# A change to a kernel

A Trainium2 kernel in raw Bass. Each change is traced through the code before it is run; then its result is given, and at the end why.

## The inputs

From the reference program:

~~~python
D_MODEL = 1024
BATCH = 1
SEQ = 256
DEPTH = 2
GRID_W = 64
CTX_LEN = 256
N_MIXERS = 3
MIX_CONV = 0
MIX_ATTN = 1
MIX_MLSTM = 2
NORM_EPS = 1e-6
FFN_HIDDEN = 2816
CONV_WIDTH = 3
ATTN_HEAD_DIM = 128
ATTN_Q_HEADS = D_MODEL // ATTN_HEAD_DIM
ATTN_KV_HEADS = 2
ATTN_GROUP = ATTN_Q_HEADS // ATTN_KV_HEADS
ATTN_Q_DIM = ATTN_Q_HEADS * ATTN_HEAD_DIM
ATTN_KV_DIM = ATTN_KV_HEADS * ATTN_HEAD_DIM
ATTN_QKV_DIM = ATTN_Q_DIM + 2 * ATTN_KV_DIM
Q_BLOCK = 128
ROPE_THETA = 10000.0
MLSTM_HEADS = 4
MLSTM_DV = D_MODEL // MLSTM_HEADS
MLSTM_DK = MLSTM_DV // 2
MLSTM_CHUNK = 64
MLSTM_KD = MLSTM_HEADS * MLSTM_DK
MLSTM_N_GATES = 4 * MLSTM_HEADS
MLSTM_KVG_DIM = MLSTM_KD + D_MODEL + MLSTM_N_GATES
MLSTM_IN_DIM = MLSTM_KVG_DIM + MLSTM_KD + D_MODEL
N_MEM = 256
D_MIX = D_MODEL
SB_HEADS = 8
SB_HEAD_DIM = (D_MIX // 2) // SB_HEADS
SB_WIDTH = SB_HEADS * SB_HEAD_DIM
SB_BLOCK = 128
RET_HEADS = 4
RET_HEAD_DIM = (D_MIX // 2) // RET_HEADS
RET_WIDTH = RET_HEADS * RET_HEAD_DIM
def setup_inputs(seed=0):
    out = dict(first_inputs(seed))
    for name, value in second_inputs(seed + 1).items():
        if name != "x":
            out[name + "_2"] = value
    return out
def setup_inputs(seed=0):
    import zlib
    import numpy as np
    out = dict(_drawn_inputs(seed))
    spreads = {}
    factors = {'attn_q_g': 6.551,
     'attn_k_g': 6.704,
     'mix_norm_2': 3.548,
     'sb_norm_2': 4.801,
     'ret_norm_2': 5.603,
     'xa_norm_2': 8.0,
     'mem_norm_2': 7.642,
     'peer_norm_2': 8.139,
     'final_norm_2': 32.161}
    for name, (base, spread) in spreads.items():
        noise = np.random.default_rng([zlib.crc32(name.encode()), seed]).standard_normal(out[name].shape)
        drawn = base * np.exp(spread * noise) if base else spread * noise
        out[name] = jnp.asarray(drawn.astype(out[name].dtype))
    for name, factor in factors.items():
        out[name] = (out[name] * factor).astype(out[name].dtype)
    return out
~~~

## The kernel

This version passes the check below. Parts that the changes do not touch are left out, as marked.

~~~python
from contextlib import ExitStack, contextmanager
import numpy as np
P = 128
D = 1024
KD = D // P
TOK = 256
F = 2816
# ... lines 8 to 15 stand in the diff
UNIT = 1024
UNITS_1 = 4 * (2 * KF + 2 * KD * 2) + 24 + 8 + 12 + 8
UNITS_ROUTED = 28 + 8 + 8 + 16 + 8 + 16 + 4
UNITS_2 = UNITS_ROUTED + 2 * 128
UNITS = UNITS_1 + 2 * UNITS_2
HALF = KF // 2
# ... lines 22 to 27 left out
PH, PK, NK = 8, 16, 128
SPAN = 384
CTX, LAT = slice(0, TOK), slice(TOK, 2 * TOK)
ROUTING, SPREAD, TRIP = NK // 4, 4, 12
GROUPS = TOK // SPREAD
TRIPS, TRIP_GROUPS = (NK - ROUTING) // TRIP, TRIP * 2 // 3
SPREAD_BEHIND = (1, 2, 3, 4, 6, 7, 8, 9)
PAIRS = NK // 2
# ... lines 36 to 42 stand in the diff
CONST_COLS = P * len(CONSTS) + 1
MIX_CONSTS = ["ones64", "tri", "causal"]
MIX_COLS = P * len(MIX_CONSTS) + 2 * TOK + RH * SPAN
V_MODB, V_NORMG, V_CONVK, V_QG, V_KG, V_C = 0, 288, 384, 408, 409, 410
VEC_COLS = 426
LAYER_VECS = 40
# ... lines 49 to 57 left out
class Tally:
    def __init__(self, name):
        self.name, self.n, self.loops = name, 0, []
    def at(self, n):
        value = n
        for reg, per in self.loops:
            value = reg * per + value
        return value
    def next(self, k=1):
        self.n += k
        return self.at(self.n)
    def value(self, ahead=0):
        return self.at(self.n + ahead)
# ... lines 71 to 85 left out
def two_blocks(nc, io):
# ... lines 87 to 91 left out
    with ctx:
        def sb(name, cols, dt=f32):
            return ctx.enter_context(nc.sbuf_tensor(name, [P, cols], dt))
        sems = {}
        def sem(name):
            sems[name] = ctx.enter_context(nc.semaphore(name))
            return sems[name]
# ... lines 99 to 101 left out
        low = sb("low", SLOTS * UNIT, f32r)
        picked = sb("picked", 2 * TOK)[:, :].rearrange("p (a t) -> p a t", a=2)
        gates_of = sb("gates_of", TOK, f32r)[:, :]
        consts = sb("consts", CONST_COLS)
# ... lines 106 to 112 stand in the diff
        heads = sb("heads", 48)
        head_roots, head_inverse = heads[:, 0:24], heads[:, 24:48]
        cond = sb("cond", 16)
        region = raw_at + (nc.sbuf_base - raw_at + 255) // 256 * 256
# ... lines 117 to 120 left out
            def take(self, name, cols, dt=f32, **dims):
                start, self.at = self.at, self.at + cols
                assert self.at <= self.end, (name, self.at - self.end)
                tile = nc.alloc_sbuf_tensor_at(name, [P, cols], dt, offset=region + 4 * start)[:, :]
                if dims:
                    (k, n), = dims.items()
                    tile = tile.rearrange(f"p ({k} t) -> p {k} t", **{k: n})
                return tile
# ... lines 129 to 135 left out
        def arena(first=0):
            return Area(arena_at + first, arena_cols - first)
# ... lines 138 to 142 left out
        x1 = area.take("x1", KD * 512, k=KD)
        h1 = area.take("h1", KD * 512, k=KD)
        squares1 = h1
# ... lines 146 to 153 left out
        mod = area.take("mod", 288)
        gain = area.take("gain", 96)
        late_junk = area.take("late_junk", UNIT)
        vecs = area.take("vecs", VEC_COLS)
# ... lines 158 to 160 left out
        up3_hi = arena(up_at + AHEAD).take("up3_hi", HALF * TOK, f32r, k=HALF)
        up3_lo = arena(up_at + HALF * 512 + AHEAD).take("up3_lo", HALF * TOK, f32r, k=HALF)
        conv_in = arena(up_at + HALF * 512).take("conv_in", KD * 512, k=KD)
        conv_out = h1
# ... lines 165 to 170 stand in the diff
        av = area.take("av", 4 * 256, c=4)
        area.at += AHEAD
        ao_hi = area.take("ao_hi", QH * TOK, f32r, k=QH)
        ao_lo = area.take("ao_lo", QH * TOK, f32r, k=QH)
# ... lines 175 to 216 left out
        sums = area.take("sums", 16 * PK * PK)
# ... lines 218 to 239 left out
        cond_rows = Area(0, HOT).take("cond_rows", 2 * D, s=2)
        cond_row = Area(acts_at, ACTS).take("cond_row", 2 * D)[0:1, :]
        ones_row = picked[0:1, 0, 0:P]
# ... lines 243 to 259 left out
        after = P * len(MIX_CONSTS)
        cos_r, sin_r = tables_m[:, after:after + TOK], tables_m[:, after + TOK:after + 2 * TOK]
        decay = tables_m[:, after + 2 * TOK:MIX_COLS]
        eps = consts[:, CONST_COLS - 1:CONST_COLS]
        ident, ones = const("ident"), const("ones")
        ps_pairs = [ctx.enter_context(nc.psum_tensor(f"bank{n}", [P, 1024], f32)) for n in range(4)]
        ps = [ps_pairs[n // 2][:, n % 2 * 512:(n % 2 + 1) * 512] for n in range(8)]
        sum_row = late_junk[0:1, 0:512]
# ... lines 268 to 285 left out
        def mod_col(layer, sub, kind, tile, stream, n=1):
            c = ((layer * 9 + sub * 3 + kind) * KD + tile) * 2 + stream
            return mod[:, c:c + n]
        def gain_col(layer, sub, tile, stream):
            c = ((layer * 3 + sub) * KD + tile) * 2 + stream
            return gain[:, c:c + 1]
# ... lines 292 to 298 stand in the diff
            "mod_used_pe",
            "mod_used_dve",
            "late_full0", "late_full1",
            "late_used",
            "high_ready",
            "low_ready",
            "split",
# ... lines 306 to 312 stand in the diff
            "gate_ready",
            "activated",
            "product_ready",
            "residual_added",
# ... lines 317 to 329 left out
        ]:
            sem(name)
        S = sems
# ... lines 333 to 336 left out
        def _(sp):
            unit = Tally("unit_used")
            def issue(src, cols=UNIT):
                n = unit.n
                if n >= SLOTS:
                    sp.wait_ge(S["low_ready"], unit.value(1 - SLOTS))
                sp.dma_start(raw[:, n % SLOTS * UNIT:n % SLOTS * UNIT + cols], src).then_inc(raw_full[n % SLOTS], 16)
                unit.next()
            def stream(src, count, first=0):
# ... lines 346 to 356 left out
            def stream_down(src, half):
                with repeat(sp, KD // 4, [unit], {"unit_used": 8}) as i:
                    for o in range(4):
# ... lines 360 to 383 stand in the diff
            for n in range(4):
                if n == 1:
                    stream(io["conv_in"], 24)
# ... lines 387 to 395 left out
            for layer in range(LAYERS):
# ... lines 397 to 406 left out
                def acts_load(pair, slot, stored=1):
                    if stored:
                        sp.wait_ge(S[f"spilled{slot}"], spilled[slot].next(16 * stored))
                    sp.dma_start(acts_in[:, 2 * slot:2 * slot + 2, :], acts_dram[pair]).then_inc(S[f"acts_back{slot}"], 16)
# ... lines 411 to 414 left out
                sp.wait_ge(S["weighted"], weighted.next(2))
# ... lines 416 to 421 left out
                sp.wait_ge(S["weighted"], weighted.next(NK - 6))
# ... lines 423 to 425 left out
            sp.wait_ge(S["left_ready"], 1)
            sp.wait_ge(S["right_ready"], 1)
            sp.dma_start(io["out"][0], rows_out[:, 0, :]).then_inc(S["out_stored"], 16)
            for half, ready in enumerate(("left_ready", "right_ready")):
                sp.wait_ge(S[ready], 2)
                sp.dma_start(io["out"][1][:, half * 512:(half + 1) * 512], rows_out[:, 1, half * 512:(half + 1) * 512])\
                    .then_inc(S["out_stored"], 16)
            sp.wait_ge(S["out_stored"], 48)
        @block.gpsimd
        def _(pool):
            T = tallies()
            all_t = list(T.values())
            def low_part(slot):
                col = slice(slot * UNIT, (slot + 1) * UNIT)
                pool.wait_ge(S["high_ready"], T["high_ready"].next())
                pool.tensor_tensor(low[:, col], raw[:, col], high[:, col].bitcast(f32), ALU.subtract)\
                    .then_inc(S["low_ready"], 1)
            def low_parts(units):
# ... lines 444 to 449 stand in the diff
                for slot in range(SLOTS):
                    low_part(slot)
                low_parts(UNITS_H - SLOTS)
# ... lines 453 to 459 left out
        def _(pe):
            T = tallies()
            all_t = list(T.values())
            unit = T["unit_used"]
            def take():
                slot = unit.n % SLOTS
                pe.wait_ge(S["low_ready"], unit.next())
                return [part[:, slot * UNIT:(slot + 1) * UNIT] for part in (high, low)]
# ... lines 468 to 499 left out
            def wait(name, k=1):
                pe.wait_ge(S[name], T[name].next(k))
            def stay_busy(n, bank):
                for _ in range(n):
                    pe.matmul(ps[bank][:, P:2 * P], ident, ones, start=True, stop=True)
            def norm_sums(sq, cols, gathered=True, alone=True):
                def add(k):
# ... lines 507 to 510 left out
                if gathered:
                    wait("gathered")
# ... lines 513 to 516 left out
                for k in ((KD - 1,) if gathered else range(KD)):
                    wait("squared")
                    mm = add(k)
                mm.then_inc(S["summed"], 1)
            def norm_scale(cols, alone=True, late=False):
                if alone and not late:
                    stay_busy(*FILL_INVERSE)
                wait("inverted")
# ... lines 525 to 527 left out
                mm.then_inc(S["scale_ready"], 1)
                if alone:
                    stay_busy(*((2, 6) if late else FILL_TILE[cols.stop - cols.start]))
# ... lines 531 to 542 stand in the diff
                        pe.matmul(banks[n], a[0], b[0], start=(k == 0), stop=False)
                        pe.matmul(banks[n], a[1], b[0], start=False, stop=False)
                    wait("split")
                    for n in range(len(outs)):
                        a, b = parts(n, k)
                        pe.matmul(banks[n], a[0], b[1], start=False, stop=False)
                T["normed"].next(per_tile * (KD - KD // 2))
                for n in range(len(outs)):
                    for k in range(KD // 2, KD):
                        if n == 0:
                            wait("split")
# ... lines 554 to 560 stand in the diff
                    wait("product_ready")
                    project(ps[f % 2][:, 0:t], rhs)
# ... lines 563 to 569 stand in the diff
                    for f in range(4):
                        tile(f)
                for f in range(n % 4):
                    tile(f)
            def down_tiles(cols):
                def hidden_tile(k):
                    if k in (0, HALF - 1):
                        pe.wait_ge(S["product_ready"], T["product_ready"].value(2 - (k == 0)))
                t = cols.stop - cols.start
                rhs = pair(up_hi, up_lo) if t == 512 else pair(up3_hi, up3_lo)
                def tile(o, ready=None):
                    wait("residual_added")
                    for k0, nk in DOWN:
                        project(ps[4 + o % 2][:, 0:t], rhs, nk, k0, HALF, ready)
                for o in range(4):
                    tile(o, None if o else hidden_tile)
                with repeat(pe, KD // 4 - 1, all_t, {"unit_used": 8, "residual_added": 4}):
                    for o in range(4):
                        tile(o)
            def first_tiles(rhs, banks):
                w, done = {}, {0: 0, 1: 0}
                def part(o, n=KD):
                    if o not in w:
                        w[o] = take()
                    tiles = range(done[o], min(done[o] + n, KD))
# ... lines 595 to 609 left out
            def project_couple(outs, rhs, ready, woven=False):
                w = [take() for _ in outs]
                def tiles(n, ks):
# ... lines 613 to 654 left out
            def softmax_heads(items, score, scored, v, n_out, keys, begun, begin, banks_free=None):
# ... lines 656 to 661 left out
                def weigh_values(n):
                    h = items[n][0]
                    wait("flip_copied")
                    if n >= 2:
                        wait("split")
# ... lines 667 to 673 left out
                for n in range(count + 3):
# ... lines 675 to 679 left out
                        pe.wait_ge(S["evacuated"], banks_free)
                    if 2 <= n < count + 2:
                        flip(n - 2)
# ... lines 683 to 690 stand in the diff
                    mm = pe.matmul(ps[2 + 2 * s + half][:, :], ones_row, cond_row[:, col:col + 512], start=True, stop=True)
                mm.then_inc(S["cond_spread"], 1)
# ... lines 693 to 708 stand in the diff
                    down_tiles(cols)
# ... lines 710 to 731 stand in the diff
                if k < 2:
                    pe.wait_ge(S["product_ready"], T["product_ready"].value(1 + k))
                if k >= 4:
# ... lines 735 to 756 left out
            def turn(bank, by, part):
# ... lines 758 to 1045 left out
        def _(act):
            T = tallies()
            all_t = list(T.values())
            def wait(name, k=1):
                act.wait_ge(S[name], T[name].next(k))
            def refill():
                n = T["unit_used"].n - 1
                slot, value = n % SLOTS, 16 * (n // SLOTS + 2)
                for reg, per in T["unit_used"].loops:
                    assert per % SLOTS == 0
                    value = reg * (per // SLOTS * 16) + value
                act.wait_ge(raw_full[slot], value)
# ... lines 1058 to 1065 left out
            def square(x, sq, k, cols, first=None):
                out = first if first is not None and k == 0 else sq[:, k, cols]
                act.activation(out, x[:, k, cols], ACT.Square).then_inc(S["squared"], 1)
# ... lines 1069 to 1071 left out
            def residual_squares(x, sq, cols, units, table=True, gained=None):
                if table:
                    act.preload_act_table_set("sqrt_and_others")
                for o in range(KD):
# ... lines 1076 to 1078 left out
                    act.wait_ge(S["residual_added"], T["residual_added"].value(2))
                    if gained:
                        hi, gain_at = gained
                        act.activation(hi[:, o, :], x[:, o, :], ACT.Copy, scale=gain_at(o))                            .then_inc(S["normed"], 1)
                    square(x, sq, o, cols, ps[7][:, TOK:2 * TOK] if sq is squares2 else None)
                    used(first)
            def roots(cols):
# ... lines 1086 to 1094 stand in the diff
                        act.activation(out, h1[:, k, cols], ACT.Identity,
                                       bias=mod_col(layer, sub, 0, k, stream)).then_inc(S["normed"], 1)
            def high_of(hi, whole, used_behind):
                for k in range(KD):
                    wait("scaled")
                    act.activation(hi[:, k, :], whole(k), ACT.Copy).then_inc(S["normed"], 1)
# ... lines 1101 to 1104 left out
            def late_load(slot, pair):
                act.wait_ge(S["late_used"], T["late_used"].value(1))
                act.dma_start(late_raw[:, slot * 2 * UNIT:(slot + 1) * 2 * UNIT], io["mod_late"][pair])\
                    .then_inc(S[f"late_full{slot}"], 16)
            def activate_tiles(n, func, t, late=None, last=False):
                def tile(f, pair):
                    wait("unit_used")
                    wait("product_ready")
# ... lines 1113 to 1124 left out
            def to_sbuf(outs, func=ACT.Copy, first=0):
                for u, out in enumerate(outs, first):
                    wait("unit_used")
                    act.activation(by_halves(out), unpaired(ps[u % 4][:, 0:out.shape[-1]]), func).then_inc(S["evacuated"], 1)
                    refill()
            def rows_to_sbuf(outs, units, bank=0):
                used(units)
                for s, out in enumerate(outs):
                    act.activation(out, ps[bank + s][:, 0:out.shape[-1]], ACT.Copy).then_inc(S["evacuated"], 1)
            def softmax_heads(items, scale, keys, out, n_out, ahead=None):
# ... lines 1135 to 1138 left out
                def result(n):
                    wait("pv_ready")
                    act.activation(out(*items[n]), ps[4 + n % 2][:, 0:n_out * P].rearrange("p (o t) -> p o t", o=n_out),
                                   ACT.Copy).then_inc(S["o_copied"], 1)
                def exponentials(n):
                    wait("max_ready")
                    act.activation(exps(n, keys), score_bank(n)[:, 0:keys], ACT.Exp,
                                   bias=stats[:, 2 + n % 2:3 + n % 2], scale=scale(n),
                                   accum_out=stats[:, 4 + n % 2:5 + n % 2]).then_inc(S["exp_ready"], 1)
# ... lines 1148 to 1151 left out
                for n in range(count + 3):
                    if n >= 3:
                        result(n - 3)
                    if 2 <= n < count + 2:
# ... lines 1156 to 1183 stand in the diff
                activate_tiles(HALF, ACT.Silu, cols.stop - cols.start, late[1])
                residual_squares(x, sq, cols if x is x1 else slice(0, TOK), 2, gained=gained)
            def ffn(layer, sub, cols, streams, *more):
# ... lines 1187 to 1193 stand in the diff
            used(8)
            residual_squares(x1, squares1, both, 1)
            ffn(0, 2, both, two, (2 * HALF + KD, 3 * HALF + KD))
            ffn(1, 0, both, two, (4 * HALF + KD, None))
            roots(both)
            shift(1, 1, two)
            def heads_to_sbuf(parts, first):
                for u, (out, squared) in enumerate(parts):
# ... lines 1202 to 1204 left out
                    act.activation(by_halves(squared), bank, ACT.Square).then_inc(S["evacuated"], 1)
# ... lines 1206 to 1217 left out
            def values():
                used(1)
                for s in range(4):
                    act.activation(av[:, s, :], ps[2 + s][:, 0:KVH * HD], ACT.Copy).then_inc(S["evacuated"], 1)
# ... lines 1222 to 1228 left out
            for layer in range(LAYERS):
# ... lines 1230 to 1377 left out
                def keep_spread(g, first):
                    wait("spread")
                    sums = ps_pairs[1 + g % 2][:, :].rearrange("p (q n a) -> p a n q", q=SPREAD, a=2)
# ... lines 1381 to 1409 left out
                for b in range(4):
                    T["residual_added"].next()
                    act.wait_ge(S["residual_added"], T["residual_added"].value(2))
                    for k in (2 * b, 2 * b + 1):
                        act.activation(h2_hi[:, k, :], x2[:, k, :], ACT.Copy,
                                       scale=vecs2[:, LAYER_VECS + k:LAYER_VECS + k + 1])\
# ... lines 1416 to 1418 left out
            def row_root(s):
                wait("row_biased")
                act.wait_ge(S["row_squared"], 2 * s + 2)
                act.activation(row_roots[:, s:s + 1], row_parts[:, 2 * s + 1:2 * s + 2], ACT.Sqrt, bias=row_bias[:, s:s + 1],
                               scale=1.0 / D).then_inc(S["row_rooted"], 1)
# ... lines 1424 to 1436 left out
        def _(dve):
            T = tallies()
            all_t = list(T.values())
            def wait(name, k=1):
                dve.wait_ge(S[name], T[name].next(k))
            def mark(ins):
                ins.then_inc(S["dve_step"], 1)
                T["dve_step"].next()
            def settle():
                dve.wait_ge(S["dve_step"], T["dve_step"].value())
            def hold():
                dve.memset(idle[:, 13:14], 0.0)
# ... lines 1449 to 1463 stand in the diff
                                                 op0=ALU.mult, op1=ALU.mult).then_inc(S[done], 1)
                    if split and k >= 1:
                        split(k - 1)
                if split:
                    split(KD - 1)
            def gather(sq, k, cols, part=None):
                wait("squared")
# ... lines 1471 to 1475 left out
                if k == KD - 2:
                    settle()
                    dve.memset(idle[:, 11:12], 0.0).then_inc(S["gathered"], 1)
            def lower(lo, whole, hi):
                return dve.tensor_tensor(lo, whole, hi.bitcast(f32), ALU.subtract)
            def low_parts(units):
                for _ in range(units):
                    slot = T["high_ready"].n % SLOTS
                    col = slice(slot * UNIT, (slot + 1) * UNIT)
                    wait("high_ready")
                    lower(low[:, col], raw[:, col], high[:, col]).then_inc(S["low_ready"], 1)
# ... lines 1487 to 1497 left out
                        dve.tensor_tensor(by_halves(conv_in[:, j, :]), a, b, ALU.mult).then_inc(S["product_ready"], 1)
# ... lines 1499 to 1512 left out
            def add_tile(o, j, layer, sub, streams, x=x1, banks=ps[4:6]):
                for n, (c, stream) in enumerate(streams):
                    col = ((layer * 9 + sub * 3 + 2) * KD) * 2 + stream
# ... lines 1516 to 1562 left out
            def late_sum(slot, u, stream):
                dve.wait_ge(S["late_used"], T["late_used"].next())
                dve.tensor_tensor_reduce(out=late_junk,
                                         in0=late_raw[:, (2 * slot + u) * UNIT:(2 * slot + u + 1) * UNIT], in1=cond_rows[:, stream, :],
                                         scale=1.0, scalar=0.0, op0=ALU.mult, op1=ALU.add,
                                         accum_out=mod_sums[:, 0, 2 * u + stream:2 * u + stream + 1])\
# ... lines 1569 to 1580 left out
            def add_gained(parts, first, begun=ps[4:6]):
                for o in range(KD):
# ... lines 1583 to 1586 left out
                    dve.tensor_copy(by_halves(x2[:, o, :]), total).then_inc(S["residual_added"], 1)
                    wait("normed")
                    dve.scalar_tensor_tensor(out=by_halves(parts[1][:, o, :]), in0=total,
                                             scalar=layer_vecs[:, first + o:first + o + 1],
                                             in1=by_halves(parts[0][:, o, :].bitcast(f32)), op0=ALU.mult, op1=ALU.subtract)\
                        .then_inc(S["split"], 1)
# ... lines 1593 to 1596 left out
            def softmax_heads(count, scale, keys, parts, n_out, low_behind=None):
# ... lines 1598 to 1603 left out
                def lower_result(n):
                    wait("o_copied")
                    hi, lo = parts(n)
                    lower(lo, ps[4 + n % 2][:, 0:n_out * P].rearrange("p (o t) -> p o t", o=n_out), hi)\
                        .then_inc(S["split"], 1)
# ... lines 1609 to 1614 left out
                for n in range(count + 3):
# ... lines 1616 to 1618 left out
                        normalise(n - 1)
                    if n == low_behind:
                        low_parts(1)
# ... lines 1622 to 1664 stand in the diff
                                              scalar=1.0, in1=vecs[:, V_NORMG + c:V_NORMG + c + 2 * KD],
                                              op0=ALU.add, op1=ALU.mult))
                settle()
                dve.memset(idle[:, 12:13], 0.0).then_inc(S["vectors_ready"], 1)
# ... lines 1669 to 1672 left out
            both = slice(0, 512)
            two, one = [(CTX, 1), (LAT, 0)], [(LAT, 0)]
            def modulated(layer, sub, cols, streams, **first):
                def split(k):
                    for c, stream in streams:
                        wait("normed")
                        hi, lo = (h1_hi[:, k, c], h1_lo[:, k, c]) if len(streams) == 2 else (h3_hi[:, k, :], h3_lo[:, k, :])
# ... lines 1680 to 1686 stand in the diff
            def own_residual(k):
                T["residual_added"].next(k)
                dve.wait_ge(S["residual_added"], T["residual_added"].value(2))
            def ffn(layer, sub, cols, streams, late=(None, None), *more, then=None, **first):
                modulated(layer, sub, cols, streams, **first)
                for half in range(2):
                    product_tiles(HALF, cols.stop - cols.start, late=late[half])
                    if half == 0:
                        halve_gate(layer, sub)
                        if late[half] == 4 * HALF + KD:
                            add_down_late(layer, sub, streams)
                        else:
                            add_down(layer, sub, streams)
                    else:
# ... lines 1701 to 1707 stand in the diff
            taps = lambda k, w: vecs[:, V_CONVK + w * KD + k:V_CONVK + w * KD + k + 1]
            dst = lambda k: conv_out[:, k, :].rearrange("p (s t) -> p s t", s=2)
            src = lambda k: conv_in[:, k, :].rearrange("p (s t) -> p s t", s=2)
# ... lines 1711 to 2177 left out
def constant_columns():
# ... lines 2179 to 2188 left out
    half, turn = 32, np.zeros((P, P))
# ... lines 2190 to 2205 left out
        for col, s0, q0, n in ((0, 0, 0, TOK), (TOK, P, P, P)):
# ... lines 2207 to 2217 left out
def row_units(w, cols):
    w = paired(w, cols)
    k = UNIT // cols
    n = w.shape[-1] // cols
# ... lines 2222 to 2228 stand in the diff
    return v.reshape(-1, P).T
def features(x):
    return np.ascontiguousarray(x.T.reshape(KD, P, -1).transpose(1, 0, 2))
def kernel(**inputs):
# ... lines 2233 to 2236 left out
    w13 = a["ffn_w13"].reshape(4, D, 2, KF, P).transpose(0, 1, 3, 2, 4).reshape(4, D, 2 * F)
# ... lines 2238 to 2250 left out
    vecs = np.concatenate([
# ... lines 2252 to 2255 left out
    early, late = mod_units(a["mod_w"])
# ... lines 2257 to 2290 left out
    feeds, io = {}, {}
    for name, array in arrays.items():
        array = np.ascontiguousarray(array)
        feeds[f"in_{name}"] = array
        io[name] = nc.dram_tensor(f"in_{name}", array.shape, mybir.dt.from_np(array.dtype), kind="ExternalInput").ap()
    io["out"] = nc.dram_tensor("out", (2, P, D), mybir.dt.float32, kind="ExternalOutput").ap()
# ... lines 2297 to 2299 left out
~~~

## The check

Each version is built for the chip and then run in the instruction-level simulator with its race detector on. The run must end, and the outputs must be finite and agree with the reference within bounds. A version can fail by a data race, a semaphore race, a deadlock, NaN or inf, wrong values, a read of memory that it has not written, or a refusal by the build. The simulator fills memory that was never written with NaN and refuses most reads of bytes that still belong to an earlier tile.

## Change 1, to the kernel above

~~~diff
--- before.py
+++ after.py
@@ -8,8 +8,11 @@
 KF = F // P
 SLOTS = 4
 MOD_UNITS = 144
-MOD_TILE = [3, 0, 4, 5, 1, 6, 2, 7]
-MOD_BY_PE, MOD_BY_DVE = (1, 4, 6), (0, 2, 3, 5, 7)
+MOD_TILE = [3, 0, 4, 5, 6, 1, 7, 2, 0, 3, 1, 4, 2, 5, 6, 7]
+MOD_BY_PE, MOD_BY_DVE = (1, 5, 7, 9, 11, 13, 14, 15), (0, 2, 3, 4, 6, 8, 10, 12)
+MOD_AHEAD = 4
+MOD_BANK = 16
+FIRST_TURNS = [(0, (0, 1)), (1, (0, 1)), (0, (2, 3)), (1, (2, 3)), (2, (0, 1, 2, 3)), (3, (0, 1, 2, 3))]
 EARLY = 2 * KD
 LATE_PAIRS = (MOD_UNITS - EARLY) // 2
 JUNK = 5
@@ -36,7 +39,6 @@
 UNITS_POOL = UNITS_ROUTED + NK - (SLOTS - 1)
 FILL_SQUARES, FILL_INVERSE = {512: (5, 7), 256: (2, 7)}, (3, 7)
 FILL_TILE = {512: (8, 6), 256: (4, 6)}
-FILL_FIRST = 5
 HIDDEN = -1e30
 UNITS_H = 28
 CONSTS = ["ident", "ones", "iota", "zeros"]
@@ -106,7 +108,7 @@
         vecs2 = sb("vecs2", VEC2_COLS)
         layer_vecs = sb("layer_vecs", LAYER_VECS)
         stats = sb("stats", 64)
-        mod_sums = sb("mod_sums", 4 * len(MOD_BY_DVE))[:, :].rearrange("p (b n) -> p b n", b=2)
+        mod_sums = sb("mod_sums", 20)[:, :].rearrange("p (b n) -> p b n", b=2)
         idle = sb("idle", 16)
         rms = sb("rms", 16)
         roots_of, inverse_of, query_scale, key_scale, row_scale = rms[:, 0:4], rms[:, 4:8], rms[:, 8:10], rms[:, 10:12], rms[:, 12:14]
@@ -165,6 +167,8 @@
         area = arena(up_at)
         mod_raw = area.take("mod_raw", 8 * UNIT)
         mod_junk = area.take("mod_junk", JUNK * UNIT)
+        mod_raw_late = arena(2 * KD * 512).take("mod_raw_late", 8 * UNIT)
+        mod_unit = [(mod_raw, mod_raw_late)[n // 8][:, n % 8 * UNIT:(n % 8 + 1) * UNIT] for n in range(EARLY)]
         area = arena(up_at)
         qk = area.take("qk", 6 * 512, c=6)
         qk_squares = area.take("qk_squares", 6 * 512, c=6)
@@ -292,7 +296,8 @@
         cond_loaded = sem("cond_loaded")
         x_loaded = sem("x_loaded")
         loaded = sem("loaded")
-        mod_full = [sem(f"mod_full{s}") for s in range(8)]
+        mod_full = [sem(f"mod_full{n}") for n in range(EARLY)]
+        row_loaded = sem("row_loaded")
         raw_full = [sem(f"raw_full{s}") for s in range(SLOTS)]
         unit_used = sem("unit_used")
         for name in [
@@ -306,7 +311,6 @@
             "mem_loaded", "mix_loaded",
             "x2_stored", "x2_back",
             "ones_ready", "cond_spread", "cond_ready",
-            "mod_added", "row_summed", "row_kept",
             "vectors_ready",
             "squared", "gathered", "summed", "rooted", "inverted", "scale_ready", "scaled", "normed",
             "key_scale", "tile_high", "tile_low",
@@ -360,24 +364,19 @@
                         for k0, nk in DOWN:
                             first = (half * HALF + k0) * P
                             issue(src[i * 4 + o, :, first:first + nk * P], nk * P)
-            def mod_load(s, unit):
-                sp.dma_start(mod_raw[:, s * UNIT:(s + 1) * UNIT], io["mod_w"][unit]).then_inc(mod_full[s], 16)
+            def mod_load(first, last):
+                for n in range(first, last):
+                    sp.dma_start(mod_unit[n], io["mod_w"][n]).then_inc(mod_full[n], 16)
+            sp.dma_start(cond_row, io["cond_rows"]).then_inc(row_loaded, 16)
             sp.dma_start(vecs, io["vecs"]).then_inc(cond_loaded, 16)
-            sp.dma_start(cond_row, io["cond_rows"]).then_inc(cond_loaded, 16)
-            for s in range(8):
-                mod_load(s, s)
+            mod_load(0, MOD_AHEAD)
             sp.dma_start(consts[:, :], io["consts"]).then_inc(x_loaded, 16)
             sp.dma_start(x1[:, :, CTX], io["ctx"]).then_inc(x_loaded, 16)
             sp.dma_start(x1[:, :, LAT], io["x"]).then_inc(x_loaded, 16)
-            by_pe, by_dve = Tally("mod_used_pe"), Tally("mod_used_dve")
-            by_dve.n = JUNK + len(MOD_BY_DVE)
-            for s in range(8):
-                if s in MOD_BY_PE:
-                    sp.wait_ge(S["mod_used_pe"], by_pe.next())
-                else:
-                    sp.wait_ge(S["mod_used_dve"], by_dve.next())
-                mod_load(s, 8 + s)
-            for s in range(SLOTS):
+            mod_load(MOD_AHEAD, EARLY - 2)
+            issue(io["w13"][0])
+            mod_load(EARLY - 2, EARLY)
+            for s in range(1, SLOTS):
                 issue(io["w13"][s])
             sp.dma_start(vecs2[:, :], io["vecs2"]).then_inc(loaded, 16)
             sp.dma_start(tables_a, io["tables_a"]).then_inc(loaded, 16)
@@ -444,6 +443,13 @@
                 with repeat(pool, units // SLOTS, all_t, {"high_ready": SLOTS}):
                     for slot in range(SLOTS):
                         low_part(slot)
+            pool.memset(picked, 1.0).then_inc(S["ones_ready"], 1)
+            pool.wait_ge(S["squared"], T["squared"].next())
+            for k in range(1, KD):
+                pool.wait_ge(S["squared"], T["squared"].next())
+                if k > 1:
+                    pool.wait_ge(S["gathered"], T["gathered"].next())
+                pool.tensor_tensor(squares1[:, 0, :], squares1[:, 0, :], squares1[:, k, :], ALU.add).then_inc(S["gathered"], 1)
             T["high_ready"].n = UNITS_1 + SLOTS
             for layer in range(LAYERS):
                 pool.wait_ge(S["low_ready"], T["high_ready"].value())
@@ -531,12 +537,27 @@
             def norm(sq, cols):
                 norm_sums(sq, cols)
                 norm_scale(cols)
-            def project_first(outs, rhs, per_tile=1):
-                w = [take() for _ in outs]
+            def project_first(outs, rhs, per_tile=1, staged=False):
+                w = [] if staged else [take() for _ in outs]
                 def parts(n, k):
                     return [part[:, k * P:(k + 1) * P] for part in w[n]], [in_pairs(part) for part in rhs[n](k)]
                 banks = [pairs_of(out) for out in outs]
-                for k in range(KD // 2):
+                if staged:
+                    for n, tiles in FIRST_TURNS:
+                        if n == len(w):
+                            w.append(take())
+                        for k in tiles:
+                            if n == 0:
+                                wait("normed", per_tile)
+                            a, b = parts(n, k)
+                            pe.matmul(banks[n], a[0], b[0], start=(k == 0), stop=False)
+                            pe.matmul(banks[n], a[1], b[0], start=False, stop=False)
+                        for k in tiles:
+                            if n == 0:
+                                wait("split")
+                            a, b = parts(n, k)
+                            pe.matmul(banks[n], a[0], b[1], start=False, stop=False)
+                for k in range(0 if staged else KD // 2):
                     wait("normed", per_tile)
                     for n in range(len(outs)):
                         a, b = parts(n, k)
@@ -554,7 +575,7 @@
                         a, b = parts(n, k)
                         mm = product3(banks[n], a, b, False, k == KD - 1)
                     mm.then_inc(unit_used, 1)
-            def up_tiles(n, cols, fresh=False):
+            def up_tiles(n, cols, fresh=False, staged=False):
                 t = cols.stop - cols.start
                 rhs = pair(h1_hi, h1_lo) if t == 512 else pair(h3_hi, h3_lo)
                 def tile(f):
@@ -563,7 +584,7 @@
                     project(ps[2 + f % 2][:, 0:t], rhs)
                 if fresh:
                     wait("product_ready", 2)
-                    project_first([ps[n][:, 0:t] for n in (0, 2, 1, 3)], [rhs] * 4, t // TOK)
+                    project_first([ps[n][:, 0:t] for n in (0, 2, 1, 3)], [rhs] * 4, t // TOK, staged)
                     for f in range(2, 4):
                         tile(f)
                 with repeat(pe, n // 4 - fresh, all_t, {"unit_used": 8, "product_ready": 4}):
@@ -683,8 +704,13 @@
                     for o, tiles in begin.get(n - count, ()):
                         begun(o, tiles)
                 wait("split", 2)
+            def stay_warm(n, cols=512):
+                for _ in range(n):
+                    pe.matmul(ps[7][:, 0:cols], picked[:, 0, 0:P], picked.rearrange("p a t -> p (a t)")[:, 0:cols],
+                              start=True, stop=True)
             wait("ones_ready")
-            pe.wait_ge(cond_loaded, 32)
+            stay_warm(2)
+            pe.wait_ge(row_loaded, 16)
             for s in range(2):
                 for half in range(2):
                     col = s * D + half * 512
@@ -693,16 +719,13 @@
             wait("cond_ready")
             cond_v = cond[:, :].rearrange("p (k s) -> p k s", s=2)
             both = slice(0, 512)
-            def mod_products(half, between=None):
-                wait("mod_added")
-                for u, s in enumerate(MOD_BY_PE):
-                    pe.wait_ge(mod_full[s], 16 * half + 16)
-                    for k in range(KD):
-                        mm = pe.matmul(ps[half][:, 2 * u:2 * u + 2], mod_raw[:, s * UNIT + k * P:s * UNIT + (k + 1) * P],
-                                       cond_v[:, k, :], start=(k == 0), stop=(k == KD - 1))
-                    mm.then_inc(S["mod_used_pe"], 1)
-                    if between and u == 0:
-                        between()
+            def mod_product(n):
+                pe.wait_ge(mod_full[n], 16)
+                col = MOD_BANK + n // 8 * 2 * KD + 2 * MOD_TILE[n]
+                for k in range(KD):
+                    mm = pe.matmul(ps[6][:, col:col + 2], mod_unit[n][:, k * P:(k + 1) * P], cond_v[:, k, :],
+                                   start=(k == 0), stop=(k == KD - 1))
+                mm.then_inc(S["mod_used_pe"], 1)
             def hidden_layer(cols):
                 for half in range(2):
                     up_tiles(HALF, cols, fresh=(half == 0))
@@ -710,22 +733,25 @@
             def ffn(cols):
                 norm(squares1, cols)
                 hidden_layer(cols)
-            mod_products(0)
+            mod_product(1)
+            stay_warm(4)
+            for n in (5, 7, 9):
+                mod_product(n)
+                stay_warm(1, TOK)
+            mod_product(11)
             pe.wait_ge(x_loaded, 48)
-            for k in range(KD):
-                wait("squared")
-                mm = pe.matmul(ps[7][:, :], ones, squares1[:, k, :], start=(k == 0), stop=(k == KD - 1))
-            mm.then_inc(S["row_summed"], 1)
-            def first_sums():
-                wait("row_kept")
-                for c in range(4):
-                    mm = pe.matmul(ps[6][:, c:c + 1], sum_row[:, c * P:(c + 1) * P], ones[0:1, 0:1], start=True, stop=True)
-                mm.then_inc(S["summed"], 1)
-            mod_products(1, first_sums)
+            wait("gathered", KD - 1)
+            T["squared"].next(KD)
+            for c in range(4):
+                mm = pe.matmul(ps[6][:, c:c + 1], squares1[:, 0, c * P:(c + 1) * P], ones[:, 0:1], start=True, stop=True)
+            mm.then_inc(S["summed"], 1)
+            mod_product(13)
             norm_scale(both, alone=False)
-            stay_busy(FILL_FIRST, 6)
-            wait("mod_added", 2)
-            hidden_layer(both)
+            mod_product(14)
+            mod_product(15)
+            for half in range(2):
+                up_tiles(HALF, both, fresh=(half == 0), staged=(half == 0))
+                down_tiles(both)
             norm(squares1, both)
             up_tiles(KD, both, fresh=True)
             for k in range(KD):
@@ -1086,9 +1112,11 @@
                 wait("summed")
                 n = (cols.stop - cols.start) // P
                 act.activation(roots_of[:, 0:n], ps[6][:, 0:n], ACT.Sqrt, bias=eps, scale=1.0 / D).then_inc(S["rooted"], 1)
-            def shift(layer, sub, streams):
+            def shift(layer, sub, streams, behind=None):
                 wait("vectors_ready")
                 for k in range(KD):
+                    if behind and 2 <= k < 1 + SLOTS:
+                        behind(k - 1)
                     for cols, stream in streams:
                         wait("scaled")
                         out = h1_hi[:, k, cols] if len(streams) == 2 else h3_hi[:, k, :]
@@ -1156,28 +1184,29 @@
                         flip(n - 2)
                     if n < count and not (ahead and n == 0):
                         exponentials(n)
-            act.wait_ge(cond_loaded, 32)
+            act.wait_ge(cond_loaded, 16)
             act.activation(cond[:, :], vecs[:, V_C:V_C + 16], ACT.Silu).then_inc(S["cond_ready"], 1)
             for s in range(2):
                 wait("cond_spread")
-                act.activation(cond_rows[:, s, :], ps_pairs[1 + s][:, :], ACT.Silu).then_inc(S["cond_ready"], 1)
+                act.activation(ps_pairs[1 + s][:, :], ps_pairs[1 + s][:, :], ACT.Silu).then_inc(S["cond_ready"], 1)
             act.preload_act_table_set("sqrt_and_others")
             both = slice(0, 512)
             act.wait_ge(x_loaded, 48)
             squares(x1, squares1, both)
-            wait("row_summed")
-            act.activation(sum_row, ps[7][0:1, :], ACT.Copy).then_inc(S["row_kept"], 1)
-            for s in range(SLOTS):
+            act.wait_ge(S["cond_ready"], 3)
+            for s in range(2):
+                act.activation(cond_rows[:, s, :], ps_pairs[1 + s][:, :], ACT.Copy).then_inc(S["cond_ready"], 1)
+            roots(both)
+            def first_high(s):
                 act.wait_ge(raw_full[s], 16)
                 act.activation(high[:, s * UNIT:(s + 1) * UNIT], raw[:, s * UNIT:(s + 1) * UNIT], ACT.Copy)\
                     .then_inc(S["high_ready"], 1)
-                if s == 0:
-                    roots(both)
+            first_high(0)
             two, one = [(CTX, 1), (LAT, 0)], [(LAT, 0)]
             def layer_gain(first):
                 return lambda k: layer_vecs[:, first + k:first + k + 1]
-            def hidden_layer(layer, sub, cols, streams, late=(None, None), x=x1, sq=squares1, gained=None):
-                shift(layer, sub, streams)
+            def hidden_layer(layer, sub, cols, streams, late=(None, None), x=x1, sq=squares1, gained=None, behind=None):
+                shift(layer, sub, streams, behind)
                 activate_tiles(HALF, ACT.Silu, cols.stop - cols.start, late[0])
                 down_units(16)
                 T["residual_added"].next(KD)
@@ -1187,7 +1216,7 @@
                 roots(cols)
                 hidden_layer(layer, sub, cols, streams, *more)
             late_load(0, 0)
-            hidden_layer(0, 0, both, two, (0, HALF))
+            hidden_layer(0, 0, both, two, (0, HALF), behind=first_high)
             roots(both)
             shift(0, 1, two)
             activate_tiles(KD, ACT.Copy, 512, 2 * HALF)
@@ -1449,15 +1478,15 @@
             def invert(n):
                 wait("rooted")
                 dve.reciprocal(inverse_of[:, 0:n], roots_of[:, 0:n]).then_inc(S["inverted"], 1)
-            def norm(x, h, cols, gains, done, split=None, inverted=False, last_low=False, kept_low=False):
+            def norm(x, h, cols, gains, done, split=None, inverted=False, ahead=None, kept_low=False):
                 if not inverted:
                     invert((cols.stop - cols.start) // P)
                 if kept_low:
                     low_parts(1)
                 wait("scale_ready")
                 for k in range(KD):
-                    if last_low and k == 1:
-                        low_parts(1)
+                    if ahead and k in ahead:
+                        ahead[k]()
                     for c, g in gains(k):
                         dve.scalar_tensor_tensor(out=h[:, k, c], in0=x[:, k, c], scalar=g,
                                                  in1=ps[7][:, c.start - cols.start:c.stop - cols.start],
@@ -1622,43 +1651,55 @@
                     if n >= 3:
                         lower_result(n - 3)
             T["gelu_done"].n = 2
-            credit = {"mod_added": 2, "product_ready": 2, "residual_added": 2, "gelu_done": 2,
+            credit = {"product_ready": 2, "residual_added": 2, "gelu_done": 2,
                       "spread_copied": 2, "spread": 2, "mod_used_dve": JUNK, "late_used": 1}
             for c, name in enumerate([name for name, n in credit.items() for _ in range(n)]):
                 dve.memset(stats[:, 32 + c:33 + c], 0.0).then_inc(S[name], 1)
-            dve.memset(ones_row, 1.0).then_inc(S["ones_ready"], 1)
             wait("cond_ready")
             hold()
-            n_dve = 2 * len(MOD_BY_DVE)
-            for half in range(2):
-                c = 16 * half
-                units = list(enumerate(MOD_BY_DVE))
-                for turn in ([[(u, s, stream) for u, s in units] for stream in range(2)] if half == 0 else
-                             [[(u, s, stream) for stream in range(2)] for u, s in units]):
-                    if half == 0:
-                        wait("cond_ready")
-                    for u, s, stream in turn:
-                        n = T["mod_used_dve"].n % JUNK
-                        dve.wait_ge(mod_full[s], 16 * half + 16)
-                        dve.wait_ge(S["mod_used_dve"], T["mod_used_dve"].next())
-                        dve.tensor_tensor_reduce(out=mod_junk[:, n * UNIT:(n + 1) * UNIT],
-                                                 in0=mod_raw[:, s * UNIT:(s + 1) * UNIT], in1=cond_rows[:, stream, :],
-                                                 scale=1.0, scalar=0.0, op0=ALU.mult, op1=ALU.add,
-                                                 accum_out=mod_sums[:, half, 2 * u + stream:2 * u + stream + 1])\
-                            .then_inc(S["mod_used_dve"], 1)
-                if half == 1:
-                    low_parts(1)
-                    invert(4)
-                    low_parts(SLOTS - 2)
-                wait("mod_used_pe", len(MOD_BY_PE))
-                n = 2 * len(MOD_BY_PE)
-                dve.tensor_tensor(mod[:, c:c + n], ps[half][:, 0:n], vecs[:, c + V_MODB:c + V_MODB + n], ALU.add)\
-                    .then_inc(S["mod_added"], 1)
-                dve.wait_ge(S["mod_used_dve"], T["mod_used_dve"].value(JUNK))
-                mark(dve.tensor_tensor(mod[:, c + n:c + n + n_dve], mod_sums[:, half, :],
-                                       vecs[:, c + n + V_MODB:c + n + V_MODB + n_dve], ALU.add))
-                settle()
-            dve.wait_ge(S["mod_added"], 2 + EARLY // 8)
+            def mod_sum(n, stream):
+                half, u = n // 8, sum(m // 8 == n // 8 for m in MOD_BY_DVE if m < n)
+                junk = T["mod_used_dve"].n % JUNK
+                dve.wait_ge(mod_full[n], 16)
+                dve.wait_ge(S["mod_used_dve"], T["mod_used_dve"].next())
+                dve.tensor_tensor_reduce(out=mod_junk[:, junk * UNIT:(junk + 1) * UNIT], in0=mod_unit[n],
+                                         in1=ps_pairs[1 + stream][:, :], scale=1.0, scalar=0.0, op0=ALU.mult, op1=ALU.add,
+                                         accum_out=mod_sums[:, half, 2 * u + stream:2 * u + stream + 1])\
+                    .then_inc(S["mod_used_dve"], 1)
+            def mod_biased(first, sums):
+                c = slice(first, first + sums.shape[-1])
+                mark(dve.tensor_tensor(mod[:, c], sums, vecs[:, c.start + V_MODB:c.stop + V_MODB], ALU.add))
+            def first_gain(first, last):
+                mark(dve.scalar_tensor_tensor(out=gain[:, first:last], in0=mod[:, 2 * KD + first:2 * KD + last], scalar=1.0,
+                                              in1=vecs[:, V_NORMG + first:V_NORMG + last], op0=ALU.add, op1=ALU.mult))
+                settle()
+            for stream in range(2):
+                wait("cond_ready")
+                for n in MOD_BY_DVE[:2]:
+                    mod_sum(n, stream)
+            for n in MOD_BY_DVE[2:]:
+                for stream in range(2):
+                    mod_sum(n, stream)
+                if n == 8:
+                    wait("mod_used_pe", 3)
+                    dve.wait_ge(S["mod_used_dve"], T["mod_used_dve"].value(JUNK))
+                    mod_biased(0, ps[6][:, MOD_BANK:MOD_BANK + 6])
+                    mod_biased(6, mod_sums[:, 0, 0:10])
+            invert(4)
+            wait("mod_used_pe", 2)
+            dve.wait_ge(S["mod_used_dve"], T["mod_used_dve"].value(JUNK))
+            mod_biased(16, mod_sums[:, 1, 0:6])
+            mod_biased(22, ps[6][:, MOD_BANK + 22:MOD_BANK + 26])
+            settle()
+            first_gain(0, 10)
+            dve.memset(idle[:, 12:13], 0.0).then_inc(S["vectors_ready"], 1)
+            wait("cond_ready", 2)
+            low_parts(1)
+            def last_mods():
+                wait("mod_used_pe", 3)
+                mod_biased(26, ps[6][:, MOD_BANK + 26:MOD_BANK + 32])
+                settle()
+                first_gain(10, 16)
             def make_gain(layer, sub):
                 c = (layer * 3 + sub) * 2 * KD
                 mark(dve.scalar_tensor_tensor(out=gain[:, c:c + 2 * KD], in0=mod_col(layer, sub, 1, 0, 0, 2 * KD),
@@ -1680,7 +1721,7 @@
                         ins = dve.scalar_tensor_tensor(out=lo, in0=h1[:, k, c], scalar=mod_col(layer, sub, 0, k, stream),
                                                        in1=hi.bitcast(f32), op0=ALU.add, op1=ALU.subtract)
                     ins.then_inc(S["split"], 1)
-                if not first.get("kept_low"):
+                if not first.get("kept_low") and not first.get("ahead"):
                     make_gain(layer, sub)
                 T["scaled"].next(KD * len(streams))
                 norm(x1, h1, cols, lambda k: [(c, gain_col(layer, sub, k, s)) for c, s in streams], "scaled", split, **first)
@@ -1701,7 +1742,8 @@
                         add_last(layer, sub, cols, streams, 2, *more, then=then)
                     own_residual(KD)
             T["squared"].next(KD)
-            ffn(0, 0, both, two, (0, HALF), inverted=True, last_low=True, then=(0, 1))
+            ffn(0, 0, both, two, (0, HALF), inverted=True, then=(0, 1),
+                ahead={3: lambda: low_parts(1), 4: lambda: low_parts(1), 5: last_mods, 6: lambda: low_parts(1)})
             modulated(0, 1, both, two, kept_low=True)
             product_tiles(KD, 512, split=False, late=2 * HALF)
             dve.wait_ge(S["product_ready"], 2 + KF + KD)
@@ -2222,7 +2264,7 @@
     return np.ascontiguousarray(w.reshape(KD // k, k, P, n, cols).transpose(3, 0, 2, 1, 4)).reshape(-1, P, UNIT)
 def mod_units(w):
     ways = [column_units(w).reshape(-1, 8, P, UNIT), w.transpose(0, 2, 1).reshape(-1, 8, P, UNIT)]
-    early = np.stack([ways[s in MOD_BY_DVE][:EARLY // 8, MOD_TILE[s]] for s in range(8)], axis=1).reshape(-1, P, UNIT)
+    early = np.stack([ways[n in MOD_BY_DVE][n // 8, MOD_TILE[n]] for n in range(EARLY)])
     late = ways[1].reshape(-1, 2, P, UNIT)[EARLY // 2:].transpose(0, 2, 1, 3)
     return early, late.reshape(-1, P, 2 * UNIT)
 def columns(v):
~~~

### Trace

1. The diff in order.
- `MOD_TILE` has sixteen entries; new PE/DVE split, `MOD_AHEAD`, `MOD_BANK`, `FIRST_TURNS`. `FILL_FIRST` goes.
- `mod_sums` takes 20 columns.
- `mod_raw_late` is placed at `arena(2 * KD * 512)`.
- `mod_full` becomes sixteen semaphores, `row_loaded` is new, and three names go.
- SP loads all mod units without waits.
- Pool fills `picked` and adds the squares.
- PE: staged first projection, `stay_warm` in bank 7, mod products and token sums in bank 6.
- ACT: Silu in place in banks 2-5, later copies to `cond_rows`, high parts of units 1-3 inside `shift`.
- DVE: `mod_sum` reads PSUM; biases and gains come in two parts; `ahead` callbacks.
- Host packing goes by unit.

2. Does each sum land in its own column? PE units 1, 5, 7 have tiles 0, 1, 2, so `col` is 16, 18, 20, read by `ps[6][:, MOD_BANK:MOD_BANK + 6]` into mod 0:6. DVE units 0, 2, 3, 4, 6 have tiles 3 to 7, with u = 0 to 4, giving mod 6:16. Units 8, 10, 12 have tiles 0, 1, 2, giving mod 16:22. PE units 9 and 11 have tiles 3 and 4: columns 38:42, which are `MOD_BANK + 22:MOD_BANK + 26`. Units 13, 14, 15 give mod 26:32. The host's `ways[n in MOD_BY_DVE][n // 8, MOD_TILE[n]]` matches this.

3. Are gains ready before use? `first_gain(0, 10)` reads mod 16:26 after `settle()`, and settles again. It covers tiles 0 to 4. `last_mods` runs at k = 5 and fills 10:16 with settles on both sides, just before tile 5 reads column 10. ACT's bias columns 0:16 precede the `vectors_ready` increment. `make_gain` is skipped through `first.get("ahead")`, so it does not repeat this work.

4. `cond_ready` counts: ACT gives 1 for `cond`, 2 and 3 for the in-place Silus, 4 and 5 for the copies. DVE waits at 1, then 2 and 3 at the streams, then `wait("cond_ready", 2)` gives 5. PE waits for 1. ACT itself waits for 3 before re-reading its PSUM output. `late_sum` reads `cond_rows` after DVE has seen 5. The in-place Silu is fp32 in PSUM, and `tensor_tensor_reduce` has only one PSUM input, the other being `mod_unit[n]`; both are legal by the Trainium skill's PSUM page.

5. Can PE overwrite banks 2-5 too early? The first write to `ps[2]` follows waits on `normed` and `low_ready`. `normed` needs `scaled`, and DVE reaches `scaled` only after waiting for `cond_ready` 5 and all its `mod_used_dve` completions. The ACT copies and DVE reads are therefore complete.

6. Pool adds: squared is waited at 1, then 2 to 8; gathered at 1 to 6 before adds k = 2 to 7. Each add waits for its predecessor, and the last makes gathered 7. PE uses `wait("gathered", KD - 1)`, then advances its squared tally by 8. The next norm waits for gathered 8, needing one more DVE increment. Operands are fp32 in SBUF. The matmul takes 128 token columns as stationary and `ones[:, 0:1]` as moving, producing one sum per token partition, the layout `roots` needs. Scaling later overwrites `squares1` only behind `rooted`.

7. Does the high/low interleaving deadlock? ACT makes high 0 after `roots`; DVE lowers it before `norm`. At ACT k = 2, 3, 4, units 1, 2, 3 are made before that tile's `wait("scaled")`. DVE asks for them at k = 3, 4 and 6, having already scaled tiles 0-2, 0-3 and 0-5. DVE at k = 5 needs `mod_used_pe` 8; PE issues 13, 14 and 15 before the staged projection, needing only loads and `inverted`, given earlier. No cycle appears.

8. Staged accumulation: n = 0 takes tiles (0, 1), (2, 3); n = 1 the same; n = 2 and 3 take all four. Each k appears once per bank, and `start=(k == 0)` is met first in each. Only n = 0 waits for `normed`, 2 per tile, and `split`, one per tile since `ins.then_inc` is outside the stream loop. Later n reuse tiles already waited for. The groups occupy banks 0, 2, 1, 3, so no clear crosses a group. Middle turn (0, (2, 3)) precedes unit 2's take, and the last turn is n = 3.

9. Loads: `row_loaded` at 16 guards `cond_row`; `cond_loaded` at 16 guards `vecs`, reaching DVE through ACT. Each mod unit has a semaphore of its own. `picked` is written fully by Pool before PE waits `ones_ready`. `issue` keeps unit order 0, 1, 2, 3, so raw slots are unchanged.

10. Is `mod_raw_late` disjoint? It covers arena columns 8192 to 16384. `mod_raw` and its junk occupy 13312 columns from `up_at`. Disjointness needs `up_at` at or above 16384. The definition of `up_at`, the arena and `late_raw` are left out. The assertion in `take` checks only the end. This stays open and is a real risk, since units 8-15 load with no wait on earlier readers.

11. Bank sharing: DVE reads `ps[6][:, 16:22]` after three PE products while PE can write unit 9 at 38:40. ACT's copies of banks 2-5 can also overlap DVE's `mod_sum` reads, and ACT's `roots` read of bank 6 can overlap unit 13. The bytes are disjoint or read-only, so no value depends on order. The PSUM page says such pairs collide on the chip, read with read included. Whether the simulator's detector works by bank or by bytes is not printed. Nothing orders these pairs, so this is the main exposure.

12. Weighing: counts, columns, gains, accumulation and queue order all close. Two matters remain: the same-bank overlaps of step 11 and the unseen placement of step 10, both of which would appear as a race. If detection goes by bytes and the arena leaves the room, the version should pass. The riskiest new access is PE's write of banks 2-5 after the Silu rows, closed by `wait("cond_ready", 2)` before `norm`. The forecast leans to a pass, with a race as the alternative.

Verdict before the run: it passes the check (chance of passing: 62 in 100).

### Result

The version failed with a data race.

~~~text
PsumBankConflict: PSUM bank conflict (core 0): Activation READ(bank1) and the earlier DVE READ(bank1) both use PSUM bank 2, partitions 0-31, and nothing orders them: the earlier instruction is DVE instruction #26 and engine Activation is only synchronized with DVE instructions through #0.
Prior Instruction I-21618 : DVE TENSOR_TENSOR_REDUCE wait:S[mod_used_dve]>=5 out=[dt.float32@mod_junk_71_set+4096:[[5120, 128], [1, 1024]], dt.float32@mod_sums_set+4:[[20, 128], [1, 1]]] in=[dt.float32@mod_raw_70_set+3072:[[8192, 128], [1, 1024]], dt.float32@bank1_set:[[1024, 128], [1, 1024]], 0, 1] isa_opcode=174 verify=True op_name=TENSOR_TENSOR_REDUCE rd1_en=True subdim=0 shape=CustomDveShape.TTSS imm2=0.0 row=1 perf_max=0 stateful=False 
Current Instruction I-17482 : ACT Activation wait:S[cond_ready]>=3 out=[dt.float32@cond_rows_126_set:[[2048, 128], [1, 1024]]] in=[dt.float32@bank1_set:[[1024, 128], [1, 1024]], 0, 1, 0] func=ActivationFunctionType.Copy  update:S[cond_ready]++1
~~~

## Trying a fix

Step 11 found it. I-21618 is `mod_sum(3, 0)`, DVE's fifth sum (`mod_used_dve` >= 5), reading bank 2; ACT's I-17482 copies it after only its own `cond_ready` 3. The copies need all 21 `mod_used_dve`; step 11's bank 6 pairs need separate banks.

~~~diff
--- before.py
+++ after.py
@@ -722,7 +722,8 @@
             def mod_product(n):
                 pe.wait_ge(mod_full[n], 16)
+                bank = 0 if n < 8 else 1 if n < 14 else 6
                 col = MOD_BANK + n // 8 * 2 * KD + 2 * MOD_TILE[n]
                 for k in range(KD):
-                    mm = pe.matmul(ps[6][:, col:col + 2], mod_unit[n][:, k * P:(k + 1) * P], cond_v[:, k, :],
+                    mm = pe.matmul(ps[bank][:, col:col + 2], mod_unit[n][:, k * P:(k + 1) * P], cond_v[:, k, :],
                                    start=(k == 0), stop=(k == KD - 1))
                 mm.then_inc(S["mod_used_pe"], 1)
@@ -1194,8 +1195,9 @@
             act.wait_ge(x_loaded, 48)
             squares(x1, squares1, both)
+            roots(both)
             act.wait_ge(S["cond_ready"], 3)
+            act.wait_ge(S["mod_used_dve"], JUNK + 2 * len(MOD_BY_DVE))
             for s in range(2):
                 act.activation(cond_rows[:, s, :], ps_pairs[1 + s][:, :], ACT.Copy).then_inc(S["cond_ready"], 1)
-            roots(both)
             def first_high(s):
                 act.wait_ge(raw_full[s], 16)
@@ -1684,11 +1686,11 @@
                     wait("mod_used_pe", 3)
                     dve.wait_ge(S["mod_used_dve"], T["mod_used_dve"].value(JUNK))
-                    mod_biased(0, ps[6][:, MOD_BANK:MOD_BANK + 6])
+                    mod_biased(0, ps[0][:, MOD_BANK:MOD_BANK + 6])
                     mod_biased(6, mod_sums[:, 0, 0:10])
             invert(4)
-            wait("mod_used_pe", 2)
+            wait("mod_used_pe", 3)
             dve.wait_ge(S["mod_used_dve"], T["mod_used_dve"].value(JUNK))
             mod_biased(16, mod_sums[:, 1, 0:6])
-            mod_biased(22, ps[6][:, MOD_BANK + 22:MOD_BANK + 26])
+            mod_biased(22, ps[1][:, MOD_BANK + 22:MOD_BANK + 28])
             settle()
             first_gain(0, 10)
@@ -1697,6 +1699,6 @@
             low_parts(1)
             def last_mods():
-                wait("mod_used_pe", 3)
-                mod_biased(26, ps[6][:, MOD_BANK + 26:MOD_BANK + 32])
+                wait("mod_used_pe", 2)
+                mod_biased(28, ps[6][:, MOD_BANK + 28:MOD_BANK + 32])
                 settle()
                 first_gain(10, 16)
~~~

ACT copies after every DVE sum, and `roots` goes first, so `invert(4)` is not held up. Units 1, 5, 7 use bank 0 and 9, 11, 13 bank 1; both are read before `vectors_ready`, ahead of the projection. Units 14 and 15 reach bank 6 after `inverted`, hence after `roots`. The DVE counts stay 3, 3, 2. The left-out arena layout could still hide a race, but a pass is likelier. Chance of passing: 77 in 100.

The patched version passed the check.

The passing run confirms the ordered copies together with the bank split; the bank 6 hunks were not tested alone, and the patched version was not run on a chip. The patch cures, giving up the copies' overlap with DVE's sums. `first_high(0)` could precede the copies. "The copies need all 21" is too strong: stream 0's needs 20. "step 11's bank 6 pairs need separate banks" is too strong as well: a wait would also serve, and units 14 and 15 do stay in bank 6, behind `inverted`. "The DVE counts stay 3, 3, 2" is false: they were 3, 2, 3.

## Why change 1 failed

The deciding rule is in the Trainium skill's PSUM page: two engines on one bank and quadrant collide, reads included. In the kernel before change 1, ACT wrote Silu to `cond_rows` and DVE read that SBUF copy, so DVE's reductions stayed out of these banks. A chip whose reads overlapped in time would raise an error and mostly return wrong data.

The trace in hindsight. Step 11 named the failing pair, "ACT's copies of banks 2-5 can also overlap DVE's `mod_sum` reads", and called the unordered pairs "the main exposure", but left the rule open: "Whether the simulator's detector works by bank or by bytes is not printed." The check as printed does not name bank conflicts, but the PSUM page puts the hazard at bank and quadrant, whatever the bytes, and includes read against read. By that page the step's claim that "no value depends on order" is false on the chip. Step 12 then rested a pass on detection by bytes. It also named the wrong access as "The riskiest new access": PE's write of banks 2-5 was ordered, while ACT's copy of them was not.

Step 4 listed the first three increments as ACT's and noted that ACT waits for 3, but did not draw the consequence: that wait orders nothing against DVE's reductions.

Step 11's other pairs, the DVE bias read and ACT's `roots` read of bank 6 against later PE products, are conflicts by the same rule, though no message showed them. The patched version has neither: units 9, 11 and 13 go to bank 1, and units 14 and 15 reach bank 6 behind `inverted`. The placement doubt of step 10 was not borne out: the patched version passed with `mod_raw_late` where it was. The recounts in steps 2, 7 and 8 hold.

To carry over. When a change makes two engines access the same PSUM bank and quadrant, require that one access be ordered after the other's completion, in either direction, even if both only read or their bytes are disjoint. A wait that the engine's own increments satisfy orders nothing against the other engine.
